# A change to a kernel

A Trainium2 kernel in Tile. Each change is traced through the code before it is run; then its result is given, and at the end why.

## The inputs

From the reference program:

~~~python
D_MODEL = 2048
BATCH = 1
SEQ = 256
DEPTH = 1
POOL_WIDTH = D_MODEL // 4
POOL_WINDOWS = (2, 4, 8, 16)
N_POOL_GROUPS = len(POOL_WINDOWS)
POOL_GROUP = POOL_WIDTH // N_POOL_GROUPS
RWKV_WIDTH = D_MODEL - POOL_WIDTH
HEAD_SIZE = 64
N_RWKV_HEADS = RWKV_WIDTH // HEAD_SIZE
DECAY_LORA = 64
AAA_LORA = 64
GATE_LORA = 224
RWKV_IN = 3 * RWKV_WIDTH + DECAY_LORA + AAA_LORA + GATE_LORA
IN_WIDTH = POOL_WIDTH + RWKV_IN
D_FF = 5632
MACARON_WEIGHT = 0.5
N_SUBLAYERS = 3
N_MOD = 3
NORM_EPS = 1e-6
LN_X_EPS = 1e-5 * HEAD_SIZE
kernel_name = 'hybrid_pool_rwkv7_macaron_block'
_drawn_inputs = setup_inputs
def setup_inputs(seed: int = 0) -> dict:
    key = jax.random.key(seed)
    ks = jax.random.split(key, 32)
    f32 = jnp.float32
    L, D = DEPTH, D_MODEL
    def nrm(k, shape, scale):
        return jax.random.normal(k, shape, f32) * scale
    return {
        'x': nrm(ks[0], (BATCH, SEQ, D), 1.0),
        'c': nrm(ks[1], (BATCH, D), 1.0),
        'w_ada': nrm(ks[2], (L, D, N_SUBLAYERS * N_MOD * D), 0.1 * D ** -0.5),
        'b_ada': nrm(ks[3], (L, N_SUBLAYERS * N_MOD * D), 0.02),
        'norm_pre': 1.0 + nrm(ks[4], (L, N_SUBLAYERS, D), 0.05),
        'norm_post': 1.0 + nrm(ks[5], (L, N_SUBLAYERS, D), 0.05),
        'ffn1_w_gate': nrm(ks[6], (L, D, D_FF), D ** -0.5),
        'ffn1_w_up': nrm(ks[7], (L, D, D_FF), D ** -0.5),
        'ffn1_w_down': nrm(ks[8], (L, D_FF, D), D_FF ** -0.5),
        'w_in': nrm(ks[9], (L, D, IN_WIDTH), D ** -0.5),
        'mu_shift': jax.random.uniform(ks[10], (L, RWKV_IN), f32, 0.0, 1.0),
        'pool_w': nrm(ks[11], (L, N_POOL_GROUPS, POOL_GROUP, POOL_GROUP), POOL_GROUP ** -0.5),
        'pool_scale': 1.0 + nrm(ks[12], (L, POOL_WIDTH), 0.1),
        'w0': jax.random.uniform(ks[13], (L, RWKV_WIDTH), f32, -6.0, 1.0),
        'w2': nrm(ks[14], (L, DECAY_LORA, RWKV_WIDTH), 0.1 * DECAY_LORA ** -0.5),
        'a0': nrm(ks[15], (L, RWKV_WIDTH), 0.1),
        'a2': nrm(ks[16], (L, AAA_LORA, RWKV_WIDTH), 0.5 * AAA_LORA ** -0.5),
        'g2': nrm(ks[17], (L, GATE_LORA, RWKV_WIDTH), GATE_LORA ** -0.5),
        'k_k': 0.85 + nrm(ks[18], (L, RWKV_WIDTH), 0.05),
        'k_a': 1.0 + nrm(ks[19], (L, RWKV_WIDTH), 0.05),
        'r_k': nrm(ks[20], (L, N_RWKV_HEADS, HEAD_SIZE), 0.1),
        'lnx_w': 1.0 + nrm(ks[21], (L, RWKV_WIDTH), 0.05),
        'lnx_b': nrm(ks[22], (L, RWKV_WIDTH), 0.02),
        'w_out': nrm(ks[23], (L, D, D), D ** -0.5),
        'ffn2_w_gate': nrm(ks[24], (L, D, D_FF), D ** -0.5),
        'ffn2_w_up': nrm(ks[25], (L, D, D_FF), D ** -0.5),
        'ffn2_w_down': nrm(ks[26], (L, D_FF, D), D_FF ** -0.5),
    }
def setup_inputs(seed=0):
    import zlib
    import numpy as np
    out = dict(_drawn_inputs(seed))
    spreads = {}
    factors = {'w2': 8.0, 'k_k': 2.977, 'lnx_b': 5.743}
    for name, (base, spread) in spreads.items():
        noise = np.random.default_rng([zlib.crc32(name.encode()), seed]).standard_normal(out[name].shape)
        drawn = base * np.exp(spread * noise) if base else spread * noise
        out[name] = jnp.asarray(drawn.astype(out[name].dtype))
    for name, factor in factors.items():
        out[name] = (out[name] * factor).astype(out[name].dtype)
    return out
~~~

## The kernel

This version passes the check below. Parts that the changes do not touch are left out, as marked.

~~~python
# ... lines 1 to 4 stand in the diff
import concourse.tile as tile
from concourse import mybir
from concourse.bass_utils import run_bass_kernel_spmd
F32 = mybir.dt.float32
F32R = mybir.dt.float32r
AF = mybir.ActivationFunctionType
ALU = mybir.AluOpType
PSUM = bass.MemoryType.PSUM
P = 128
T = 256
D = 2048
KD = D // P
DFF = 5632
EPS = 1e-6
LN_EPS = 1e-5 * 64
FF_GROUPS = (12, 12, 12, 8)
FF_OUTER = 6
# ... lines 22 to 28 left out
NC = T // C
B = 8
LEVEL0 = B.bit_length() - 1
LOG_DECAY = -float(np.exp(-0.5))
CONST_LAYOUT = (("ident", P), ("blocks", P), ("center", C), ("tri", P), ("gmask", P),
                ("lmask", 6 * C), ("eye", C), ("recip", 4 * 16),
                ("same", P), ("bmask", C // B), ("imask", B))
def constant_pack():
    p, f = np.arange(P)[:, None], np.arange(P)[None, :]
    q, j = p % C, np.arange(C)[None, :]
    same = (p // C == f // C).astype(np.float32)
    levels = []
    for i in range(6):
        s = 1 << i
        levels.append((q == j) | ((q // (2 * s) == j // (2 * s)) & (q % (2 * s) >= s) & (j % (2 * s) < s)))
    recip = np.concatenate([1.0 / np.minimum(np.arange(1, 17), w) for w in POOL_WINDOWS])
    parts = {
        "ident": p == f,
# ... lines 47 to 51 left out
        "eye": q == j,
        "recip": np.broadcast_to(recip, (P, 64)),
        "same": p // B == f // B,
        "bmask": q // B == np.arange(C // B)[None, :],
        "imask": q % B == np.arange(B)[None, :],
    }
    return np.ascontiguousarray(np.concatenate([parts[k].astype(np.float32) for k, _ in CONST_LAYOUT], 1))
class Block:
    def __init__(self, ctx, tc, I, out):
        self.ctx, self.tc, self.nc, self.I, self.out = ctx, tc, tc.nc, I, out
        pool = lambda name, bufs, **kw: ctx.enter_context(tc.tile_pool(name=name, bufs=bufs, **kw))
# ... lines 63 to 68 stand in the diff
        return f"{s}_{self.uid}"
    def tile(self, pool, shape, dt=F32, tag=None, **kw):
        return pool.tile(shape, dt, tag=tag, name=self.name(tag), **kw)
    def constants(self):
        nc, const = self.nc, self.const
        width = sum(w for _, w in CONST_LAYOUT)
        ct = self.tile(const, [P, width], tag="consts")
        nc.sync.dma_start(ct, self.I["consts"])
        at = 0
        for key, w in CONST_LAYOUT:
            setattr(self, key, ct[:, at:at + w])
            at += w
        self.ones = self.tile(const, [P, P], tag="ones")
        nc.vector.memset(self.ones, 1.0)
        self.eps = self.tile(const, [P, 1], tag="eps")
        nc.vector.memset(self.eps, EPS)
        self.ln_eps = self.tile(const, [P, 1], tag="ln_eps")
        nc.vector.memset(self.ln_eps, LN_EPS)
    def load_columns(self, groups):
# ... lines 88 to 90 left out
        for key, ap in groups:
            n = ap.shape[0] // P
            off = 0
            while off < n:
                take = min(n - off, P - used)
                cur.append((key, ap, off, take, used))
                used += take
                off += take
                if used == P:
                    sets.append((cur, used))
                    cur, used = [], 0
        if cur:
            sets.append((cur, used))
        with self.tc.tile_pool(name="psc", bufs=2, space=PSUM) as psc, \
                self.tc.tile_pool(name="stage", bufs=2) as stage:
            for si, (items, used) in enumerate(sets):
                st = self.tile(stage, [P, P], tag="stage")
                for key, ap, off, take, at in items:
                    nc.sync.dma_start(st[at:at + take, :],
                                      ap[off * P:(off + take) * P].rearrange("(n p) -> n p", p=P))
                ps = self.tile(psc, [P, P], tag="psc")
                nc.tensor.transpose(ps[:, :used], st[:used, :], self.ident[:used, :used])
                ct = self.tile(self.const, [P, P], tag=f"cols{si}")
                nc.vector.tensor_copy(ct[:, :used], ps[:, :used])
                for key, ap, off, take, at in items:
                    self.col.setdefault(key, []).append((off, take, ct, at))
                if any(it[0] == "a0" for it in items):
                    ng = self.tile(self.const, [P, P], tag=f"ng{si}")
                    nc.vector.tensor_scalar(ng[:, :used], ct[:, :used], -1.0, None, ALU.mult)
                    for key, ap, off, take, at in items:
                        self.col.setdefault("-" + key, []).append((off, take, ng, at))
# ... lines 122 to 127 left out
        for off, take, ct, at in self.col[key]:
# ... lines 129 to 132 left out
        for off, take, ct, at in self.col[key]:
# ... lines 134 to 136 left out
    def load(self, w, kt0, nkt, c0, nc_, tag="raw", bufs=None):
        raw = self.tile(self.raws, [P, nkt, nc_], tag=tag, **({"bufs": bufs} if bufs else {}))
        self.nc.sync.dma_start(
            raw, w[kt0 * P:(kt0 + nkt) * P, c0:c0 + nc_].rearrange("(k p) c -> p k c", p=P))
        return raw
    def split(self, raw):
        nc = self.nc
        shape = list(raw.shape)
        hi = self.tile(self.split_pool, shape, F32R, tag="hi")
        lo = self.tile(self.split_pool, shape, F32R, tag="lo")
        with self.tc.high_priority():
            nc.scalar.copy(hi, raw)
            nc.vector.tensor_tensor(lo, raw, hi.bitcast(F32), ALU.subtract)
        return hi, lo
    def mm3(self, ps, hi, lo, x, start, stop):
        nc = self.nc
        nc.tensor.matmul(ps, hi, x[:, 0, :], start=start, stop=False)
        nc.tensor.matmul(ps, hi, x[:, 1, :], start=False, stop=False)
        nc.tensor.matmul(ps, lo, x[:, 0, :], start=False, stop=stop)
    def ada_begin(self, order):
# ... lines 157 to 159 left out
        self.mod = self.tile(self.const, [P, 9, KD], tag="mod")
    def ada_step(self, psum):
# ... lines 162 to 166 left out
        if k4 == 0:
            self.acc = [self.tile(self.accs, [P, 512], tag="acc") for _ in cols]
        for half in range(2):
            raws = [self.load(self.I["w_ada"], 4 * k4 + 2 * half, 2, v * D + q * 512, 512, "ada", self.ada_bufs)
                    for v, q in cols]
            for i in range(2):
                k = 4 * k4 + 2 * half + i
                ck = self.csilu[:, k:k + 1]
                for raw, acc in zip(raws, self.acc):
                    if k == 0:
                        nc.vector.tensor_scalar(acc, raw[:, i, :], ck, None, ALU.mult)
                    else:
                        nc.vector.scalar_tensor_tensor(acc, raw[:, i, :], ck, acc, ALU.mult, ALU.add)
        if k4 == 3:
            for (v, q), acc in zip(cols, self.acc):
                ps = self.tile(psum, [P, 512], tag="mm")
                for j in range(4):
                    nc.tensor.transpose(ps[:, j * P:(j + 1) * P], acc[:, j * P:(j + 1) * P], self.ident)
                m = self.mod[:, v, 4 * q:4 * q + 4]
                nc.vector.tensor_reduce(m, ps.rearrange("p (j t) -> p j t", j=4), mybir.AxisListType.X, ALU.add)
                for a, n_, ap in self.columns("b_ada", v * KD + 4 * q, 4):
                    nc.vector.tensor_tensor(m[:, a:a + n_], m[:, a:a + n_], ap, ALU.add)
# ... lines 189 to 199 left out
    def ln_exp(self, *args, **kw):
        a = self.nc.scalar.activation(*args, **kw)
        self.tc.add_manual_dep(
            a.ins, self.table.ins.name,
            mybir.DependencyInfo(mybir.DependencyClass.NoSync, mybir.DependencyReason.DATA),
            reason="activation table")
        return a
    def rsqrt(self, out, x, v, tmp, scale, bias):
        nc = self.nc
        if x is not None:
            nc.vector.tensor_scalar(v, x, scale, bias, ALU.mult, ALU.add)
        self.ln_exp(out, v, AF.Ln)
        self.ln_exp(out, out, AF.Exp, scale=-0.5)
# ... lines 213 to 218 stand in the diff
        nc.vector.tensor_tensor(block[:, 0, :], block[:, 0, :], block[:, 1, :], ALU.add)
        nc.tensor.matmul(ps, self.ones, block[:, 0, :], start=first, stop=last)
# ... lines 221 to 227 stand in the diff
        for q in range(4):
            sq = self.work()
            self.nc.scalar.activation(sq, self.xT[:, 4 * q:4 * q + 4, :], AF.Square)
            self.sums(ps, sq, q == 0, q == 3)
# ... lines 232 to 238 stand in the diff
            nc.vector.scalar_tensor_tensor(gs[:, a:a + n], self.mod[:, 3 * s + 1, 4 * q + a:4 * q + a + n], 1.0, ap,
                                           ALU.add, ALU.mult)
# ... lines 241 to 253 stand in the diff
        for a, n, ap in self.columns("norm_post", s * KD, KD):
            nc.vector.scalar_tensor_tensor(g[:, a:a + n], self.mod[:, 3 * s + 2, a:a + n], 1.0, ap,
                                           ALU.add, ALU.mult)
# ... lines 257 to 287 stand in the diff
            nc.vector.tensor_tensor(t, r, szz, ALU.mult)
            nc.vector.scalar_tensor_tensor(t, sxz, 2.0, t, ALU.mult, ALU.add)
# ... lines 290 to 300 stand in the diff
            block(q)
            for i, (w, c0, n, outs, parts) in enumerate(loads):
                raw = self.load(w, 4 * q, 4, c0, n)
                tick(q, i)
                nk = min(4, piece // n)
                if parts is not None:
                    banks = [outs() for _ in range(n // (2 * P))]
                    row = [(i * P, banks[i // 2][:, i % 2, :], i % 2 == 0, i % 2 == 1) for i in range(n // P)]
                else:
                    row = outs
                for pc in range(0, 4, nk):
                    hi, lo = self.split(raw[:, pc:pc + nk, :])
                    for off, ps, first, last in row:
                        for k in range(nk):
                            kt = 4 * q + pc + k
                            cs = slice(off, off + P)
                            start, stop = (pc + k == 0, pc + k == 3) if parts is not None else (kt == 0, kt == KD - 1)
                            self.mm3(ps, hi[:, k, cs], lo[:, k, cs], self.hT[:, kt], first and start, last and stop)
                if parts is not None:
                    for i, ps in enumerate(banks):
                        part = parts[:, 2 * i:2 * i + 2, :]
                        if q == 0:
                            nc.scalar.copy(part, ps)
                        else:
                            nc.vector.tensor_tensor(part, part, ps, ALU.add)
    def ffn(self, wg, wu, wd, every, mm, actp, block, outer_tick, spill, post_begin):
        nc = self.nc
        chunk = 0
        def tick(more=True):
            nonlocal chunk
            chunk += 1
            if more and chunk % every == 0:
                self.ada_step(mm)
        def act(gate, up):
            nonlocal last
            s = self.tile(actp, [P, T], tag="silu", bufs=2)
            last = nc.scalar.activation(s, gate, AF.Silu)
            nc.vector.tensor_tensor(s, s, up, ALU.mult)
            a = self.tile(actp, [P, 2, T], F32R, tag="act")
            nc.scalar.copy(a[:, 0, :], s)
            nc.vector.tensor_tensor(a[:, 1, :], s, a[:, 0, :].bitcast(F32), ALU.subtract)
            acts.append(a)
        last = None
        acts = []
        pss = [[self.tile(mm, [P, 2, T], tag="mm") for _ in range(FF_OUTER // 2)] for _ in range(2)]
        pick = lambda which, f: pss[which][f // 2][:, f % 2, :]
        loads = []
        for f in range(0, FF_OUTER, 4):
            for which, w in enumerate((wg, wu)):
                n = min(4, FF_OUTER - f)
                loads.append((w, f * P, n * P, [(i * P, pick(which, f + i), i % 2 == 0, i % 2 == 1)
                                                for i in range(n)], None))
        for f in range(0, spill, 2):
            for which, w in enumerate((wg, wu)):
                part = 2 * f + 2 * which
                loads.append((w, (FF_OUTER + f) * P, 2 * P, lambda: self.tile(mm, [P, 2, T], tag="mm"),
                              self.yT[:, part:part + 2, :]))
        self.outer(loads, block, outer_tick, 1024)
        for f in range(FF_OUTER):
            act(pick(0, f), pick(1, f))
        for f in range(spill):
            at = 2 * (f - f % 2) + f % 2
            act(self.yT[:, at, :], self.yT[:, at + 2, :])
        f0 = 0
        for gi, n in enumerate(FF_GROUPS):
            for f in range(f0 if gi else FF_OUTER + spill, f0 + n, 2):
                pss = []
                for w in (wg, wu):
                    ps = [self.tile(mm, [P, 2, T], tag="mm")[:, 0, :] for _ in range(2)]
                    pss.append(ps)
                    for kc in range(2):
                        raw = self.load(w, 8 * kc, 8, f * P, 2 * P)
                        tick()
                        for pc in range(2):
                            hi, lo = self.split(raw[:, 4 * pc:4 * pc + 4, :])
                            for c in range(2):
                                for k in range(4):
                                    kt = 8 * kc + 4 * pc + k
                                    cs = slice(c * P, (c + 1) * P)
                                    self.mm3(ps[c], hi[:, k, cs], lo[:, k, cs], self.hT[:, kt],
# ... lines 381 to 410 stand in the diff
        nc = self.nc
        with self.tc.tile_pool(name="psx", bufs=4, space=PSUM) as psx:
            for tt in range(2):
                raw = self.load(self.I["x"], tt, 1, 0, D)[:, 0, :]
                for q in range(4):
                    ps = self.tile(psx, [P, 512], tag="psx")
                    for j in range(4):
                        nc.tensor.transpose(ps[:, j * P:(j + 1) * P], raw[:, (4 * q + j) * P:(4 * q + j + 1) * P],
# ... lines 419 to 457 stand in the diff
            self.ada_step(self.mm)
    def mixer(self, ctx):
        nc, tc, I = self.nc, self.tc, self.I
        pool = lambda name, bufs, **kw: ctx.enter_context(tc.tile_pool(name=name, bufs=bufs, **kw))
        self.chunks = 0
        self.mm = pool("mmx", 2, space=PSUM)
        self.pa = pool("pa", 1, space=PSUM)
# ... lines 465 to 470 stand in the diff
        xa = self.tile(self.w1, [P, T], tag="xa")
        xg = self.tile(self.w1, [P, 2, T], tag="xg")
        nc.vector.memset(xw[C:C + 1, :], 1.0)
        last = []
        def lora(i, ps):
            if i == 0:
                self.shift(xa, ps, "mu_shift", 36)
                last.append(nc.scalar.activation(xw[:C, :], xa[:C, :], AF.Tanh))
            else:
                key, j = (("mu_shift", 37), ("mu_tail", 0))[i - 1]
                t = self.tile(self.small, [P, T], tag="t1", bufs=4)
                self.shift(t, ps, key, j)
                last.append(nc.scalar.activation(xg[:, i - 1, :], t, AF.Sigmoid))
        state, rkv = {}, {}
        def take(which, j, ps):
            t = self.tile(self.w2p, [P, T], tag="rkv"[which], bufs=4)
            self.shift(t, ps, "mu_shift", which * NP + j)
            rkv[j, which] = t
        def stage(n):
            if n - 2 in state:
                self.rwkv_b(n - 2, state[n - 2])
            if n - 1 in state:
                self.rwkv_m(n - 1, state[n - 1])
        bank = lambda tag: self.tile(self.pa, [P, 2, T], tag=tag)
        banks = [bank(t) for t in ("sa", "ga", "pb", "zb", "sb")]
        loads = [(w_in, lora0, 352, [(0, banks[0][:, 0, :], True, False), (P, banks[0][:, 1, :], False, True),
                                     (352 - P, banks[1][:, 0, :], True, True)], None)]
# ... lines 498 to 504 stand in the diff
        self.xw, self.xa, self.xg = xw, xa, xg
        for i in range(2):
            for which in range(3):
                take(which, i, banks[2 + which][:, i, :])
        for g in range(NP // 2):
            lw = self.load_lora(g)
            if g:
                for which in range(3):
                    self.dense(w_in, POOL_WIDTH + which * R + g * 2 * P, 2, self.hT,
                               lambda i, ps: take(which, 2 * g + i, ps))
            for i in range(2):
                j = 2 * g + i
                stage(j)
                state[j] = self.rwkv_a(j, *(rkv[j, w] for w in range(3)), lw, i)
        stage(NP)
        stage(NP + 1)
        for h in range(2):
            self.dense(w_in, h * 2 * P, 2, self.hT, lambda i, ps: self.pool_branch(2 * h + i, ps))
        for k in range(KD):
            y = self.yT[:, k, :]
            nc.scalar.copy(self.hT[:, k, 0, :], y)
# ... lines 526 to 536 stand in the diff
        PAD = 16
        pw = self.tile(self.w2p, [P, P], tag="pool_w", bufs=1)
        nc.sync.dma_start(pw, self.I["pool_w"][i])
        work = self.tile(self.w2p, [P, 2, NC, P], tag="G", bufs=3).rearrange("p a c t -> p (a c t)")
        u, *s = [work[:, n * (PAD + T):(n + 1) * (PAD + T)] for n in range(3)]
        for t in [u] + s:
            nc.vector.memset(t[:, :PAD], 0.0)
        nc.scalar.copy(u[:, PAD:], ps)
        cur, step = u, 1
        while step < win:
            nxt = s[0] if cur is not s[0] else s[1]
            nc.vector.tensor_tensor(nxt[:, PAD:], cur[:, PAD:], cur[:, PAD - step:PAD + T - step], ALU.add)
            cur, step = nxt, 2 * step
        pooled = s[0] if cur is not s[0] else s[1]
        head, rest = slice(PAD, PAD + 16), slice(PAD + 16, PAD + T)
        nc.vector.scalar_tensor_tensor(pooled[:, rest], cur[:, rest], 1.0 / win, u[:, rest], ALU.mult, ALU.subtract)
        nc.vector.tensor_tensor(pooled[:, head], cur[:, head], self.recip[:, i * 16:(i + 1) * 16], ALU.mult)
# ... lines 554 to 556 left out
        nc.scalar.activation(self.yT[:, i, :], po, AF.Copy, scale=self.column("pool_scale", i))
    def load_lora(self, g):
        nc, I = self.nc, self.I
        cs = slice(g * 2 * P, (g + 1) * 2 * P)
        w2 = self.tile(self.w2p, [C + 1, 2 * P], tag="lw2")
        a2 = self.tile(self.w2p, [P, 2 * P], tag="la2")
        g2 = self.tile(self.w2p, [P, 2, 2 * P], tag="lg2")
        nc.sync.dma_start(w2[:C, :], I["w2"][:, cs])
        nc.sync.dma_start(w2[C:C + 1, :], I["w0"][cs].rearrange("(n p) -> n p", n=1))
        nc.sync.dma_start(a2[C:, :], I["a2"][:, cs])
        nc.sync.dma_start(g2[:, 0, :], I["g2"][:P, cs])
        nc.vector.memset(g2[:32, 1, :], 0.0)
        nc.sync.dma_start(g2[32:, 1, :], I["g2"][P:, cs])
        return w2, a2, g2
    def rwkv_a(self, j, r, k, v, lw, i):
        nc = self.nc
        w2, a2, g2 = lw
        cs = slice(i * P, (i + 1) * P)
        hs = (slice(0, C), slice(C, P))
        t1 = lambda: self.tile(self.small, [P, T], tag="t1", bufs=4)
# ... lines 577 to 579 left out
        ps = sa()
        for tt in range(2):
            nc.tensor.matmul(ps[:, tt * P:(tt + 1) * P], self.xw[:, tt * P:(tt + 1) * P], w2[:, cs],
                             start=True, stop=True)
        nc.tensor.matmul(ps[:, T:], a2[C:, cs], self.xa[C:, :], start=True, stop=True)
        e = self.tile(self.w2p, [P, 2 * T], tag="sig", bufs=1)
        self.ln_exp(e[:, :T], ps[:, :T], AF.Exp, scale=-1.0)
        self.ln_exp(e[:, T:], ps[:, T:], AF.Exp, scale=-1.0, bias=self.column("-a0", j))
        self.ln_exp(e, e, AF.Ln, bias=1.0)
        self.ln_exp(e, e, AF.Exp, scale=-1.0)
# ... lines 590 to 592 left out
        nc.scalar.activation(sq, k, AF.Square, scale=k_k)
        ps = sa()
        L, ns = ps[:, :T], ps[:, T:]
        for tt in range(2):
# ... lines 597 to 602 left out
        self.ln_exp(Wi, L, AF.Exp, scale=-1.0)
# ... lines 604 to 609 left out
        nc.scalar.activation(kp, a, AF.Identity, bias=self.column("1-k_a", j), scale=self.column("k_a", j))
# ... lines 611 to 620 left out
        G = self.tile(self.w2p, [P, 2, NC, P], tag="G", bufs=3)
# ... lines 622 to 634 left out
        ps = sa()[:, :T]
        nc.tensor.matmul(ps, self.blocks, rk, start=True, stop=True)
# ... lines 637 to 639 left out
    def rwkv_m(self, j, st):
# ... lines 641 to 645 left out
        zb = lambda: self.tile(self.pa, [P, 512], tag="zb")
# ... lines 647 to 657 left out
        ps = pb()[:, :NC * B * B]
        nc.tensor.matmul(ps, self.same, dg.rearrange("p c s t -> p (c s t)"), start=True, stop=True)
        ps = ps.rearrange("p (c s t) -> p c s t", c=NC, s=B)
        x = self.tile(self.w1, [P, NC, B], tag="x")
        nc.vector.tensor_copy(x, self.imask.unsqueeze(1).broadcast_to([P, NC, B]))
        for s_ in range(B - 1):
            n = B - 1 - s_
            tmp = self.tile(self.w1, [P, NC, B], tag="xt")
# ... lines 666 to 670 left out
        ps = ch(pb()[:, :T])
# ... lines 672 to 695 left out
        ps = pb()[:, :NC * H].rearrange("p (c t) -> p c t", c=NC)
# ... lines 697 to 701 left out
        ps = zb()[:, :NC * H].rearrange("p (c t) -> p c t", c=NC)
# ... lines 703 to 708 left out
        ps = ch(pb()[:, :T])
# ... lines 710 to 720 left out
        ps = zb().rearrange("p (c t) -> p c t", c=NC)
# ... lines 722 to 725 left out
    def rwkv_b(self, j, st):
# ... lines 727 to 729 left out
        sb = lambda n: self.tile(self.pa, [P, 512], tag="sb")[:, :n]
        t2 = lambda: self.tile(self.w2p, [P, T], tag="t2", bufs=3)
        yp = self.tile(self.pa, [P, 512], tag="y")[:, :T]
        for c in range(NC):
            ps = sb(C)
            for h in range(2):
                q = hs[1 - h] if c == 0 else slice(0, P)
                nc.tensor.matmul(ps[hs[h]], G[q, h, c, :C], S0[q, c, h, :], start=True, stop=True)
            rh = self.tile(self.w2p, [P, C], tag="rh")
            nc.scalar.copy(rh, ps)
            ps = sb(C)
            for h in range(2):
                nc.tensor.matmul(ps[hs[h]], X[hs[h], c], rh[hs[h]], start=True, stop=True)
            nc.scalar.copy(SV[hs[0], c, 0, :], ps[hs[0]])
            nc.vector.tensor_copy(SV[hs[1], c, 1, :], ps[hs[1]])
            if c < NC - 1:
                ps = sb(C)
                for h in range(2):
                    nc.tensor.matmul(ps[hs[h]], bt[:, c, hs[h]], SV[:, c, h, :], start=True, stop=True)
                for h in range(2):
                    if c == 0:
                        nc.scalar.copy(S0[hs[h], 1, h, :], ps[hs[h]])
                    else:
                        nc.vector.scalar_tensor_tensor(S0[hs[h], c + 1, h, :], S0[hs[h], c, h, :],
                                                       W[hs[h], c, :], ps[hs[h]], ALU.mult, ALU.add)
            ts = slice(c * C, (c + 1) * C)
# ... lines 756 to 760 left out
        nc.scalar.activation(sq, yp, AF.Square)
        ps = sb(T)
        nc.tensor.matmul(ps, self.blocks, sq, start=True, stop=True)
        var, inv = t2(), t2()
        self.rsqrt(inv, ps, var, sq, 1.0 / C, LN_EPS)
        nc.vector.scalar_tensor_tensor(inv, yp, self.column("lnx_w", j), inv, ALU.mult, ALU.mult)
        nc.vector.scalar_tensor_tensor(inv, inv, self.column("lnx_b", j), st["bv"], ALU.add, ALU.add)
        ps = sb(T)
        for kt in range(2):
            nc.tensor.matmul(ps, st["g2"][:, kt, st["cs"]], self.xg[:, kt, :], start=kt == 0, stop=kt == 1)
        nc.vector.tensor_tensor(self.yT[:, 4 + j, :], inv, ps, ALU.mult)
    def vectors(self):
        I = self.I
        return [("norm_pre", I["norm_pre"]), ("norm_post", I["norm_post"]), ("c", I["c"]),
                ("pool_scale", I["pool_scale"]), ("k_k", I["k_k"]),
                ("b_ada", I["b_ada"]), ("a0", I["a0"]), ("k_a", I["k_a"]), ("r_k", I["r_k"]),
                ("lnx_w", I["lnx_w"]), ("lnx_b", I["lnx_b"]), ("mu_shift", I["mu_shift"][:38 * P]),
                ("mu_tail", I["mu_shift"][RWKV_IN - P:])]
    def begin(self):
        nc = self.nc
        self.xT = self.tile(self.big, [P, KD, T], tag="xT")
        self.yT = self.tile(self.big, [P, KD, T], tag="yT")
        self.hT = self.tile(self.big, [P, KD, 2, T], F32R, tag="hT")
        self.load_columns(self.vectors())
        self.csilu = self.tile(self.const, [P, KD], tag="csilu")
        for a, n, ap in self.columns("c", 0, KD):
            self.use_ln_exp([nc.scalar.activation(self.csilu[:, a:a + n], ap, AF.Silu)])
        self.load_x()
    def phase(self, ctx, raws, split, ada_bufs):
        tc = self.tc
# ... lines 791 to 807 stand in the diff
                    self.ada_step(mm)
                self.pre_block(0, q)
            def outer_tick(q, i):
                if i % 2 == 0 and q < 3:
                    self.ada_step(mm)
            self.ffn(I["ffn1_w_gate"], I["ffn1_w_up"], I["ffn1_w_down"], 3, mm, actp, block, outer_tick, FF_SPILL,
                     lambda banks: (self.ada_finish(5, mm), self.post_begin(0, 0.5, banks)))
            self.post_end(True)
        with ExitStack() as ph:
            self.phase(ph, 2, 4, 2)
# ... lines 818 to 831 stand in the diff
FLAT = {"c", "b_ada", "norm_pre", "norm_post", "mu_shift", "pool_scale", "w0", "a0", "k_k", "k_a", "r_k",
        "lnx_w", "lnx_b"}
def host_layout(inputs):
    arrays = {}
    for n in NAMES:
        a = np.asarray(inputs[n])[0]
        arrays[n] = np.ascontiguousarray(a.reshape(-1) if n in FLAT else a)
    arrays["consts"] = constant_pack()
    return arrays
def kernel(**inputs):
    arrays = host_layout(inputs)
    nc = bacc.Bacc("TRN2", target_bir_lowering=False, num_devices=1)
    I = {n: nc.dram_tensor(f"in_{n}_dram", a.shape, F32, kind="ExternalInput").ap() for n, a in arrays.items()}
    out = nc.dram_tensor("out_0_dram", (T, D), F32, kind="ExternalOutput").ap()
    with tile.TileContext(nc) as tc, ExitStack() as ctx:
        Block(ctx, tc, I, out).run()
    r = run_bass_kernel_spmd(nc, [{f"in_{n}_dram": a for n, a in arrays.items()}], core_ids=[0])
    return np.asarray(r.results[0]["out_0_dram"]).reshape(1, T, D)
~~~

## The check

Each version is built for the chip and then run in the instruction-level simulator with its race detector on. The run must end, and the outputs must be finite and agree with the reference within bounds. A version can fail by a data race, a semaphore race, a deadlock, NaN or inf, wrong values, a read of memory that it has not written, or a refusal by the build. The simulator fills memory that was never written with NaN and refuses most reads of bytes that still belong to an earlier tile. Tile gives a tile its slot at its first write; tiles of one tag take their slots in the order in which the code first writes them, while other ready work may be reordered; a deadlock over slots is found when the kernel is built. The race detector takes semaphore waits and drains, with what follows from them, as order. Queue order serves between TensorE's matmuls and transposes, except in the row-tile case below; on another engine it does not order a compute instruction's write after an earlier compute instruction's read, whatever the distance. It also counts as data races, when nothing orders them, two engines on one PSUM bank and 32-partition quadrant, reads included; two matmuls from different row tiles of one tiling mode into one bank and quadrant; and two Pool instructions in which different Q7 cores both read or both write the same 16 partitions, the cores being counted from each operand's start partition. A wait on an engine's compute instruction covers its earlier compute instructions. Most reads of SBUF or PSUM bytes last written under another tensor's name are refused, padding included.

## Change 1, to the kernel above

~~~diff
--- before.py
+++ after.py
@@ -1,4 +1,5 @@
 from contextlib import ExitStack
+from itertools import cycle
 import numpy as np
 import concourse.bacc as bacc
 import concourse.bass as bass
@@ -63,6 +64,7 @@
         self.const = pool("const", 1)
         self.big = pool("big", 1)
         self.accs = pool("accs", 2)
+        self.small = pool("small", 2)
         self.uid = 0
     def name(self, s):
         self.uid += 1
@@ -213,6 +215,14 @@
         nc.scalar.activation(tmp, out, AF.Square)
         nc.vector.scalar_tensor_tensor(tmp, v, -0.5, tmp, ALU.mult, ALU.mult)
         nc.vector.scalar_tensor_tensor(out, tmp, 1.5, out, ALU.add, ALU.mult)
+    def rsqrt_now(self, out, x, v, tmp, scale, bias):
+        nc = self.nc
+        self.ln_exp(out, x, AF.Ln, scale=scale, bias=bias)
+        nc.vector.tensor_scalar(v, x, -0.5 * scale, -0.5 * EPS, ALU.mult, ALU.add)
+        self.ln_exp(out, out, AF.Exp, scale=-0.5)
+        nc.vector.tensor_tensor(tmp, v, out, ALU.mult)
+        nc.vector.tensor_tensor(tmp, tmp, out, ALU.mult)
+        nc.vector.scalar_tensor_tensor(out, tmp, 1.5, out, ALU.add, ALU.mult)
     def sums(self, ps, block, first, last):
         nc = self.nc
         nc.vector.tensor_tensor(block[:, :2, :], block[:, :2, :], block[:, 2:, :], ALU.add)
@@ -221,7 +231,7 @@
     def rstd(self, ss, key):
         r = self.tile(self.const, [P, T], tag=key)
         v, tmp = (self.tile(self.small, [P, T], tag="t1", bufs=4) for _ in range(2))
-        self.rsqrt(r, ss, v, tmp, 1.0 / D, EPS)
+        self.rsqrt_now(r, ss, v, tmp, 1.0 / D, self.eps)
         return r
     def pre_begin(self, psum):
         ps = self.tile(psum, [P, 512], tag="mm")[:, :T]
@@ -232,7 +242,7 @@
         self.sxx = self.tile(self.const, [P, T], tag="sxx")
         self.nc.scalar.copy(self.sxx, ps)
         self.pre_r = self.rstd(self.sxx, "rpre")
-    def pre_block(self, s, q):
+    def pre_block(self, s, q, n=4):
         nc = self.nc
         gs = self.tile(self.small, [P, 4], tag="gs")
         for a, n, ap in self.columns("norm_pre", s * KD + 4 * q, 4):
@@ -241,13 +251,19 @@
         t = self.work()
         for i in range(4):
             nc.scalar.activation(t[:, i, :], self.xT[:, 4 * q + i, :], AF.Copy, scale=gs[:, i:i + 1])
-        nc.vector.tensor_tensor(t, t, self.pre_r.unsqueeze(1).broadcast_to([P, 4, T]), ALU.mult)
         for i in range(4):
+            if i % n == 0:
+                nc.vector.tensor_tensor(t[:, i:i + n, :], t[:, i:i + n, :],
+                                        self.pre_r.unsqueeze(1).broadcast_to([P, n, T]), ALU.mult)
             k = 4 * q + i
             sh = self.mod[:, 3 * s, k:k + 1]
             nc.scalar.activation(self.hT[:, k, 0, :], t[:, i, :], AF.Identity, bias=sh)
             nc.vector.scalar_tensor_tensor(self.hT[:, k, 1, :], t[:, i, :], sh, self.hT[:, k, 0, :].bitcast(F32),
                                            ALU.add, ALU.subtract)
+    def next_block(self, s, q):
+        n = 4 if q else 1
+        self.post_update(q, n)
+        self.pre_block(s, q, n)
     def post_begin(self, s, weight, banks):
         nc = self.nc
         g = self.tile(self.small, [P, KD], tag="gpost")
@@ -257,31 +273,51 @@
         if weight != 1.0:
             nc.vector.tensor_scalar(g, g, weight, None, ALU.mult)
         self.post_g, self.post_s = g, banks
+    def post_sums(self, tiles, first=False, last=False):
+        for ps, t in zip(self.post_s, tiles):
+            self.nc.tensor.matmul(ps, self.ones, t, start=first, stop=last)
     def post_block(self, q):
         nc = self.nc
-        n = 1 if q == 3 else 4
-        for k in range(4 * q, 4 * q + 4, n):
-            y, x = self.yT[:, k:k + n, :], self.xT[:, k:k + n, :]
-            first, last = k == 0, k == KD - n
-            for i in range(3):
-                if i == 1:
-                    for j in range(n):
-                        nc.scalar.activation(y[:, j, :], y[:, j, :], AF.Copy, scale=self.post_g[:, k + j:k + j + 1])
-                    if len(self.post_s) == 1:
-                        break
-                w = self.work()[:, :n, :]
-                if i == 1:
-                    nc.vector.tensor_tensor(w, x, y, ALU.mult)
-                else:
-                    nc.scalar.activation(w, y, AF.Square)
-                ps = self.post_s[i]
-                if n == 4:
-                    self.sums(ps, w, first, False)
-                else:
-                    nc.tensor.matmul(ps, self.ones, w[:, 0, :], start=False, stop=last)
+        qs = slice(4 * q, 4 * q + 4)
+        y, x = self.yT[:, qs, :], self.xT[:, qs, :]
+        tiles = []
+        for i in range(len(self.post_s)):
+            w = self.work()
+            if i == 1:
+                nc.vector.tensor_tensor(w, x, y, ALU.mult)
+            else:
+                nc.scalar.activation(w, y, AF.Square)
+            if i == 0:
+                for j in range(4):
+                    nc.scalar.activation(y[:, j, :], y[:, j, :], AF.Copy, scale=self.post_g[:, 4 * q + j:4 * q + j + 1])
+            t = self.sum()
+            nc.vector.tensor_tensor(w[:, :2, :], w[:, :2, :], w[:, 2:, :], ALU.add)
+            nc.vector.tensor_tensor(t, w[:, 0, :], w[:, 1, :], ALU.add)
+            tiles.append(t)
+        return lambda: self.post_sums(tiles, first=q == 0)
+    def post_tile(self, k, y=None):
+        nc = self.nc
+        g = self.post_g[:, k:k + 1]
+        if y is None:
+            y = self.yT[:, k, :]
+        tiles = [self.sum() for _ in self.post_s]
+        nc.scalar.activation(tiles[0], y, AF.Square)
+        if len(tiles) > 1:
+            nc.vector.scalar_tensor_tensor(tiles[1], y, g, self.xT[:, k, :], ALU.mult, ALU.mult)
+            nc.scalar.activation(tiles[2], y, AF.Square, scale=g)
+        nc.scalar.activation(self.yT[:, k, :], y, AF.Copy, scale=g)
+        return tiles
+    def post_last(self, third, fourth):
+        for i, ps in enumerate(self.post_s):
+            self.nc.tensor.matmul(ps, self.ones, third[i], start=False, stop=False)
+            self.nc.tensor.matmul(ps, self.ones, fourth[i], start=False, stop=True)
+    def post_pair(self, a, b):
+        for t, u in zip(a, b):
+            self.nc.vector.tensor_tensor(t, t, u, ALU.add)
+        return a
     def post_end(self, more):
         nc = self.nc
-        r = self.rstd(self.post_s[0], "rpost")
+        r = self.rpost = self.rstd(self.post_s[0], "rpost")
         if more:
             sxz, szz = self.post_s[1:]
             t = self.tile(self.small, [P, T], tag="t1", bufs=4)
@@ -290,11 +326,15 @@
             nc.vector.tensor_tensor(t, t, r, ALU.mult)
             nc.vector.tensor_tensor(self.sxx, self.sxx, t, ALU.add)
             self.pre_r = self.rstd(self.sxx, "rpre")
-        rb = r.unsqueeze(1).broadcast_to([P, 4, T])
-        for q in range(4):
-            qs = slice(4 * q, 4 * q + 4)
-            nc.vector.tensor_tensor(self.yT[:, qs, :], self.yT[:, qs, :], rb, ALU.mult)
-            nc.vector.tensor_tensor(self.xT[:, qs, :], self.xT[:, qs, :], self.yT[:, qs, :], ALU.add)
+    def post_update(self, q, n):
+        nc = self.nc
+        for op in (ALU.mult, ALU.add):
+            for k in range(4 * q, 4 * q + 4, n):
+                y, x = self.yT[:, k:k + n, :], self.xT[:, k:k + n, :]
+                if op == ALU.mult:
+                    nc.vector.tensor_tensor(y, y, self.rpost.unsqueeze(1).broadcast_to([P, n, T]), op)
+                else:
+                    nc.vector.tensor_tensor(x, x, y, op)
     def outer(self, loads, block, tick, piece):
         nc = self.nc
         for q in range(4):
@@ -381,30 +421,50 @@
                                              kt == 0, kt == KD - 1)
                 for c in range(2):
                     act(pss[0][c], pss[1][c])
-            if gi == len(FF_GROUPS) - 1:
+            final = gi == len(FF_GROUPS) - 1
+            pending = lambda: None
+            if final:
                 self.use_ln_exp([last])
                 post_begin([self.tile(mm, [P, 512], tag="mm")[:, :T] for _ in range(3)])
             for cb in range(4):
                 ps = [self.tile(mm, [P, 2, T], tag="mm")[:, 0, :] for _ in range(4)]
-                for kc in range(n // 4):
-                    raw = self.load(wd, f0 + 4 * kc, 4, cb * 512, 512)
-                    tick(gi < len(FF_GROUPS) - 1)
-                    for pc in range(2):
-                        hi, lo = self.split(raw[:, 2 * pc:2 * pc + 2, :])
-                        for c in range(4):
-                            for k in range(2):
-                                kt = 4 * kc + 2 * pc + k
-                                cs = slice(c * P, (c + 1) * P)
-                                self.mm3(ps[c], hi[:, k, cs], lo[:, k, cs], acts[kt],
-                                         kt == 0, kt == n - 1)
-                for c in range(4):
+                def take(c):
                     y = self.yT[:, 4 * cb + c, :]
                     if gi == 0:
                         nc.vector.tensor_copy(y, ps[c])
                     else:
                         nc.vector.tensor_tensor(y, y, ps[c], ALU.add)
-                if gi == len(FF_GROUPS) - 1:
-                    self.post_block(cb)
+                done = []
+                for kc in range(n // 4):
+                    raw = self.load(wd, f0 + 4 * kc, 4, cb * 512, 512)
+                    tick(not final)
+                    end = final and cb == 3 and kc == n // 4 - 1
+                    parts = [(pc, self.split(raw[:, 2 * pc:2 * pc + 2, :])) for pc in range(2)]
+                    for group in ([parts] * 4 if end else [[p] for p in parts]):
+                        for c in ([len(done)] if end else range(4)):
+                            for pc, (hi, lo) in group:
+                                for k in range(2):
+                                    kt = 4 * kc + 2 * pc + k
+                                    cs = slice(c * P, (c + 1) * P)
+                                    self.mm3(ps[c], hi[:, k, cs], lo[:, k, cs], acts[kt],
+                                             kt == 0, kt == n - 1)
+                        if end:
+                            if c == 2:
+                                self.post_sums(done[0])
+                            take(c)
+                            done.append(self.post_tile(4 * cb + c))
+                            if c == 1:
+                                done[0] = self.post_pair(*done)
+                pending()
+                if not final:
+                    for c in range(4):
+                        take(c)
+                elif cb < 3:
+                    for c in range(4):
+                        take(c)
+                    pending = self.post_block(cb)
+                else:
+                    self.post_last(done[2], done[3])
             f0 += n
             acts = []
     def load_x(self):
@@ -419,39 +479,57 @@
                                             self.ident)
                     nc.vector.tensor_copy(self.xT[:, 4 * q:4 * q + 4, tt * P:(tt + 1) * P],
                                           ps.rearrange("p (j t) -> p j t", j=4))
-    def store_x(self):
-        nc = self.nc
-        with self.tc.tile_pool(name="psx2", bufs=4, space=PSUM) as psx:
-            outs = [self.tile(self.raws, [P, D], tag="raw") for _ in range(2)]
-            for q in range(4):
-                for tt in range(2):
-                    ps = self.tile(psx, [P, 512], tag="psx")
-                    for j in range(4):
-                        nc.tensor.transpose(ps[:, j * P:(j + 1) * P],
-                                            self.xT[:, 4 * q + j, tt * P:(tt + 1) * P], self.ident)
-                    o = outs[tt][:, q * 512:(q + 1) * 512]
-                    nc.scalar.copy(o, ps)
-                    nc.sync.dma_start(self.out[tt * P:(tt + 1) * P, q * 512:(q + 1) * 512], o)
+    def store_x(self, mm):
+        nc = self.nc
+        outs = [self.tile(self.raws, [P, D], tag="raw") for _ in range(2)]
+        for q in range(4):
+            self.post_update(q, 2)
+            for tt in range(2):
+                ps = self.tile(mm, [P, 512], tag="mm")
+                for j in range(4):
+                    nc.tensor.transpose(ps[:, j * P:(j + 1) * P],
+                                        self.xT[:, 4 * q + j, tt * P:(tt + 1) * P], self.ident)
+                o = outs[tt][:, q * 512:(q + 1) * 512]
+                nc.scalar.copy(o, ps)
+                nc.sync.dma_start(self.out[tt * P:(tt + 1) * P, q * 512:(q + 1) * 512], o)
     def shift(self, out, ps, key, i):
         nc = self.nc
         nc.scalar.activation(out, ps, AF.Copy, scale=self.column("1-" + key, i))
         nc.vector.scalar_tensor_tensor(out[:, 1:], ps[:, :T - 1], self.column(key, i), out[:, 1:],
                                        ALU.mult, ALU.add)
-    def dense(self, w, c0, n, x, cb):
-        ps = self.tile(self.mm, [P, 2, T], tag="mm")
+    def dense(self, w, c0, n, x, cb, mid=lambda: None, banks=None):
+        if banks is None:
+            both = self.tile(self.mm, [P, 2, T], tag="mm")
+            ps = [both[:, c, :] for c in range(n)]
+        else:
+            ps = banks
         for kc in range(2):
             raw = self.load(w, 8 * kc, 8, c0, n * P)
             self.tick()
+            if kc:
+                mid()
+            tail = []
             for pc in range(4):
-                hi, lo = self.split(raw[:, 2 * pc:2 * pc + 2, :])
+                parts = self.split(raw[:, 2 * pc:2 * pc + 2, :])
+                if banks is not None and kc == 1 and pc >= 2:
+                    tail.append((pc, parts))
+                    continue
                 for c in range(n):
-                    for k in range(2):
-                        kt = 8 * kc + 2 * pc + k
-                        cs = slice(c * P, (c + 1) * P)
-                        self.mm3(ps[:, c, :], hi[:, k, cs], lo[:, k, cs], x[:, kt], kt == 0 and c == 0,
-                                 kt == KD - 1 and c == n - 1)
-        for c in range(n):
-            cb(c, ps[:, c, :])
+                    self.dense_piece(ps, x, kc, pc, parts, c, banks is not None, n)
+            for c in range(n if tail else 0):
+                for pc, parts in tail:
+                    self.dense_piece(ps, x, kc, pc, parts, c, True, n)
+                cb(c, ps[c])
+        if banks is None:
+            for c in range(n):
+                cb(c, ps[c])
+    def dense_piece(self, ps, x, kc, pc, parts, c, own, n):
+        hi, lo = parts
+        for k in range(2):
+            kt = 8 * kc + 2 * pc + k
+            cs = slice(c * P, (c + 1) * P)
+            self.mm3(ps[c], hi[:, k, cs], lo[:, k, cs], x[:, kt], kt == 0 and (own or c == 0),
+                     kt == KD - 1 and (own or c == n - 1))
     def tick(self):
         self.chunks += 1
         if self.chunks % 4 == 0 and self.ada_pos < 8 * 8:
@@ -465,6 +543,8 @@
         self.w1 = pool("w1", 1)
         self.w2p = pool("w2p", 2)
         self.work = lambda: self.tile(self.w2p, [P, 4, T], tag="G", bufs=3)
+        tags = cycle("rkv")
+        self.sum = lambda: self.tile(self.w2p, [P, T], tag=next(tags), bufs=4)
         w_in = I["w_in"]
         lora0 = POOL_WIDTH + 3 * R
         xw = self.tile(self.w1, [C + 1, T], tag="xw")
@@ -498,7 +578,7 @@
         for which in range(3):
             loads.append((w_in, POOL_WIDTH + which * R, 2 * P,
                           [(i * P, banks[2 + which][:, i, :], i == 0, i == 1) for i in range(2)], None))
-        self.outer(loads, lambda q: self.pre_block(1, q), lambda q, i: self.tick(), 512)
+        self.outer(loads, lambda q: self.next_block(1, q), lambda q, i: self.tick(), 512)
         for i in range(3):
             lora(i, banks[i // 2][:, i % 2, :])
         self.use_ln_exp(last)
@@ -526,11 +606,20 @@
             nc.vector.tensor_tensor(self.hT[:, k, 1, :], y, self.hT[:, k, 0, :].bitcast(F32), ALU.subtract)
         self.ada_finish(8, self.mm)
         self.post_begin(1, 1.0, [bank(t)[:, 0, :] for t in ("sa", "ga", "pb")])
-        for q in range(8):
+        pending = lambda: None
+        done = []
+        def tail(i, ps):
+            done.append(self.post_tile(KD - 2 + i, ps))
+        for q in range(7):
             self.dense(I["w_out"], q * 2 * P, 2, self.hT,
-                       lambda i, ps: nc.scalar.copy(self.yT[:, 2 * q + i, :], ps))
+                       lambda i, ps: nc.scalar.copy(self.yT[:, 2 * q + i, :], ps), pending)
+            pending = lambda: None
             if q % 2:
-                self.post_block(q // 2)
+                pending = self.post_block(q // 2)
+        pair = self.post_pair(*[self.post_tile(KD - 4 + i) for i in range(2)])
+        self.dense(I["w_out"], 7 * 2 * P, 2, self.hT, tail, lambda: self.post_sums(pair),
+                   [bank(t)[:, 0, :] for t in ("zb", "sb")])
+        self.post_last(*done)
         self.post_end(True)
     def pool_branch(self, i, ps):
         nc, win = self.nc, POOL_WINDOWS[i]
@@ -791,17 +880,20 @@
         self.ada_bufs = ada_bufs
         self.raws = ctx.enter_context(tc.tile_pool(name=self.name("raws"), bufs=raws))
         self.split_pool = ctx.enter_context(tc.tile_pool(name=self.name("split"), bufs=split))
-        self.small = ctx.enter_context(tc.tile_pool(name=self.name("small"), bufs=2))
-        self.work = lambda: self.tile(self.small, [P, 4, T], tag="work", bufs=2)
+    def work_pool(self, ctx):
+        pool = ctx.enter_context(self.tc.tile_pool(name=self.name("work"), bufs=2))
+        self.work = lambda: self.tile(pool, [P, 4, T], tag="work")
+        self.sum = lambda: self.tile(pool, [P, T], tag="sum", bufs=6)
     def run(self):
         I, tc = self.I, self.tc
         self.constants()
         with ExitStack() as ph:
             self.phase(ph, 4, 4, 4)
+            self.work_pool(ph)
             self.begin()
             self.ada_begin((1, 0, 2, 4, 3, 5, 7, 6, 8))
             mm = ph.enter_context(tc.tile_pool(name="mm1", bufs=8, space=PSUM))
-            actp = ph.enter_context(tc.tile_pool(name="act1", bufs=15))
+            actp = ph.enter_context(tc.tile_pool(name="act1", bufs=14))
             self.pre_begin(mm)
             def block(q):
                 while self.ada_pos < 4 * (q + 1):
@@ -818,14 +910,13 @@
             self.mixer(ph)
         with ExitStack() as ph:
             self.phase(ph, 4, 4, 4)
+            self.work_pool(ph)
             mm = ph.enter_context(tc.tile_pool(name="mm2", bufs=8, space=PSUM))
-            actp = ph.enter_context(tc.tile_pool(name="act2", bufs=15))
-            self.ffn(I["ffn2_w_gate"], I["ffn2_w_up"], I["ffn2_w_down"], 12, mm, actp, lambda q: self.pre_block(2, q), lambda q, i: None, 0,
+            actp = ph.enter_context(tc.tile_pool(name="act2", bufs=14))
+            self.ffn(I["ffn2_w_gate"], I["ffn2_w_up"], I["ffn2_w_down"], 12, mm, actp, lambda q: self.next_block(2, q), lambda q, i: None, 0,
                      lambda banks: (self.ada_finish(9, mm), self.post_begin(2, 0.5, banks[:1])))
             self.post_end(False)
-        with ExitStack() as ph:
-            self.phase(ph, 4, 4, 4)
-            self.store_x()
+            self.store_x(mm)
 NAMES = ("x", "c", "w_ada", "b_ada", "norm_pre", "norm_post", "ffn1_w_gate", "ffn1_w_up", "ffn1_w_down",
          "w_in", "mu_shift", "pool_w", "pool_scale", "w0", "w2", "a0", "a2", "g2", "k_k", "k_a", "r_k",
          "lnx_w", "lnx_b", "w_out", "ffn2_w_gate", "ffn2_w_up", "ffn2_w_down")
~~~

### Trace

1. The hunks in diff order.
   - Import of `cycle`.
   - `small` becomes a kernel-long pool.
   - `rsqrt_now` is added, and `rstd` uses it with `self.eps`.
   - `pre_block` takes a width `n`; `next_block` joins `post_update` and `pre_block`.
   - `post_block` now writes tiles from `self.sum()` and returns a lambda holding the TensorE sums. `post_sums`, `post_tile`, `post_last` and `post_pair` are new.
   - `post_end` loses its update loop, which moves to `post_update`.
   - The `ffn` down projection gets `pending`, `done`, `end` and a c-major order for the last chunk.
   - `store_x` takes `mm` and updates as it goes.
   - `dense` gets `mid`, `banks` and a tail order.
   - The mixer's `self.sum` cycles tags r, k, v with `bufs=4`; its output projection defers sums.
   - `work_pool` gives `work` 2 slots and `sum` 6 slots; `act` goes from 15 to 14.

2. `rsqrt_now`. `v = x * (-0.5*scale) - 0.5*EPS` is -0.5 times the variance plus eps. `out` becomes exp(-0.5 ln(scale*x+eps)), `tmp = v*out*out`, and `(tmp+1.5)*out` is one Newton step. The bias is a [P,1] tile that `constants` memsets before any use. The input may be a PSUM bank, read once per instruction. The values hold.

3. `pre_block` and `next_block`. With q=0, n=1: the line `for a, n, ap in self.columns(...)` sets `n` anew, to 4, before the loop over i tests it. With n=4 it multiplies the whole block at i=0. `post_update(q, n)` scales yT by `self.rpost` and then adds it to xT, over the same four tiles, before `pre_block` reads xT. `self.rpost` is set by `post_end`, which ran before. Each k is updated once: the mixer's `outer` calls q=0..3, ffn2's does the same, and `store_x` loops over q=0..3. In ffn1 `spill` parts are added to yT in its outer phase, but in ffn2 spill is 0, so there yT still holds the mixer's output until the group-0 `tensor_copy`. The mixer's first yT writes follow its `outer`. These close.

4. `post_block` in ffn1, with three banks: `self.post_begin(0, 0.5, banks)` receives all three. Does i=0 square the unscaled y, then scale it, before i=1 and i=2 read it? Yes: the four Copy activations stand inside the `if i == 0` branch. Sums are x*gy and (gy)^2, as before. Each call first-writes three `sum` tiles, one per i.

5. The `sum` slots in ffn1, whose tag has `bufs=6`. The final group has n=8, so `n // 4` is 2 chunks per cb.
   - cb=0: `pending()` is the empty lambda; then `post_block(0)` writes sum tiles 1-3.
   - cb=1: `pending()` issues block 0's matmuls, which read 1-3; `post_block(1)` writes 4-6.
   - cb=2: `pending()` reads 4-6; `post_block(2)` writes 7-9 in the slots of 1-3, already read by earlier code.
   - cb=3: 7-9 are still unread, and `pending` is their reader.

6. PSUM for the same span. `post_s` tiles take `mm` slots at their first write, which is the `pending()` of cb=1. By then cb=0 and cb=1 have first-written four tiles each, eight in all, and the three slots come from cb=0's tiles, which `take` has read. cb=2's four tiles use the remaining slot and those of cb=1 as `take` releases them. No cycle arises there.

7. cb=3, kc=1: `end` is true and `group` runs over `[parts] * 4`, with c equal to `len(done)`, 0 to 3. At c=0, `take(0)` and `post_tile(12)` first-write sum tiles 10-12, in the slots of 4-6. All six slots are now occupied: 7-9 and 10-12.

8. At c=1, `post_tile(13)` calls `tiles = [self.sum() for _ in self.post_s]` and first-writes 13-15. Which slots can they take?
   - Tiles 10-12 are `done[0]`; `self.post_pair(*done)` still adds 13-15 into them, and `self.post_sums(done[0])` at c=2 reads them. They cannot be free before 13-15 exist.
   - Tiles 7-9 are free only after `pending()` has read them. In the code `pending()` stands after the whole `kc` loop, so for cb=3 it comes after c=0..3.

9. Can the scheduler move cb=2's deferred matmuls ahead and break the wait? They are `matmul(ps, self.ones, t, start=first, stop=last)` into `post_s[i]`. The c=2 call `self.post_sums(done[0])` issues earlier in the code a matmul into the same `post_s[i]`. Tile records write-after-write dependences from the access history in code order, so `pending`'s matmul into a bank follows that of `done[0]` into it. It is not ready work that may pass.

10. The chain therefore closes. Tile 13's first write (`activation(tiles[0], y, AF.Square)`) waits for the release of one of 7-9. For any i, that release waits for the pending matmul into `post_s[i]`. That waits for the `done[0][i]` matmul into the same bank, which waits for the `post_pair` add of `done[1][i]`, which is 13, 14 or 15. With i=0, tile 7's release needs tile 13. Tiles 14 and 15 may not be first-written before 13 under one tag, so releasing 8 or 9 first is closed as well. All three ways return to tile 13. The loop exists on every schedule.

11. ffn2 passes `banks[:1]`, so each call takes one sum tile: three blocks and four `post_tile` calls make seven first writes over six slots, and the seventh takes block 0's slot, long read. No cycle there; the fault belongs to three banks.

12. The mixer has three banks but four slots on each of r, k, v, one tile per tag per call. Its `pending` goes in as `mid`, run at kc=1 of the next `dense`. `post_block(2)` ends q=5 and its sums run in q=6. `post_tile(12)` and `post_tile(13)` follow, and the pair's matmuls run as `mid` of q=7 before the tail. Per tag, the fifth write needs block 0 (read in q=2), the sixth block 1 (q=4), the seventh block 2 (q=6). All readers precede, so this closes, unlike ffn1.

13. The remaining places. `dense` with `banks` gives each column its own bank ("zb", "sb"), with `start` at kt=0 and `stop` at kt=15, and the tail order runs pc 2 and 3 for each c; at most two split pairs are held. `post_last` closes the sums with `stop=True`. The four held `hi`/`lo` pairs in ffn1 allow `parts` of two. `store_x` uses "raw" tiles of 8 KiB per partition, no larger than `load`'s pieces. Growth per ffn phase is 6 KiB for `sum` less 2 KiB for one `act` slot; the total cannot be formed from the printed lines.

14. Weighing. The only fault found is the slot cycle on `sum` in ffn1's last column block: six slots, nine tiles needed together with the reader of the oldest three placed last and pinned behind the newest by the shared `post_s` bank. It is certain on every schedule and is met when the kernel is built. The forecast is a deadlock over slots.

Verdict before the run: it deadlocks (chance of passing: 4 in 100).

### Result

The version deadlocked.

~~~text
DeadlockException: Deadlock detected!
Tile gs_1328_10032 (needed by I-10033, InstTensorScalarPtr from kernel.py::249) is waiting for a slot of tag 'gs' of pool 'small' (bufs=2); all of that tag's slots are held by gs_1266_9638, gs_1296_9828.
Tile x_1567_11275 (needed by I-11276, InstTensorCopy from kernel.py::751) is waiting for a slot of tag 'x' of pool 'w1' (bufs=1); all of that tag's slots are held by x_1424_10525.
Tile hi_1278_9710 (needed by I-9712, InstTensorCopy from kernel.py::150) is waiting for a slot of tag 'hi' of pool 'split_1257' (bufs=4); all of that tag's slots are held by hi_1269_9656, hi_1271_9669, hi_1273_9682, hi_1275_9695.
Tile sum_1240_9513 (needed by I-9516, InstActivation from kernel.py::304) is waiting for a slot of tag 'sum' of pool 'work_7' (bufs=6); all of that tag's slots are held by sum_1218_9395, sum_1220_9400, sum_1222_9405, sum_1237_9493, sum_1238_9494, sum_1239_9495.
Tile raw_1287_9776 (needed by I-9777, InstDMACopy from kernel.py::141) is waiting for a slot of tag 'raw' of pool 'raws_1256' (bufs=2); all of that tag's slots are held by raw_1277_9708, raw_1282_9742.
Tile ada_1354_10182 (needed by I-10183, InstDMACopy from kernel.py::141) is waiting for a slot of tag 'ada' of pool 'raws_1256' (bufs=2); all of that tag's slots are held by ada_1352_10174, ada_1353_10176.
Tile acc_1350_10172 (needed by I-10178, InstTensorScalarPtr from kernel.py::179) is waiting for a slot of tag 'acc' of pool 'accs' (bufs=2); all of that tag's slots are held by acc_1108_8558, acc_1109_8559.
If the tiles on a line above must be live at the same time, raise bufs= for their tag or give some of them another tag.
  line 937, in kernel: with tile.TileContext(nc) as tc, ExitStack() as ctx:
~~~

## Trying a fix

Steps 8 to 10 found it: `sum_1240_9513` waits at line 304, while the six slots hold 1218, 1220, 1222 from `post_block(2)` and 1237 to 1239 from `post_tile(12)`. The deferred reader must stand before the `end` block's `post_sums(done[0])`; a flush there supplies that.

~~~diff
--- before.py
+++ after.py
@@ -441,4 +441,7 @@
                     end = final and cb == 3 and kc == n // 4 - 1
                     parts = [(pc, self.split(raw[:, 2 * pc:2 * pc + 2, :])) for pc in range(2)]
+                    if end:
+                        pending()
+                        pending = lambda: None
                     for group in ([parts] * 4 if end else [[p] for p in parts]):
                         for c in ([len(done)] if end else range(4)):
~~~

Block 2's sums now precede tiles 10 to 12, so 13 to 15 take the slots of 7 to 9. The pair add frees 13 to 15 for 16 to 18, and `post_sums(done[0])` frees 10 to 12 for 19 to 21: six slots suffice. The reset avoids adding block 2 twice, and no `mm` first write moves. The remaining risk is a fault hidden in the mixer or ffn2, or SBUF space, whose total cannot be formed; the traced counts close. Chance of passing: 88 in 100.

The patched version passed the check.

The run confirms that the build orders the patched version and that it passes the check; it was not run on a chip. The patch cures the fault. It gives up deferring block 2's sums past the last chunk's products. The cause's "must stand before" is too strong: `bufs=9` for `sum` would also break the loop, if the space allows. No other printed place needs mending.

## Why change 1 failed

The rule comes from the check's statement: a tile takes its slot at its first write, and tiles of one tag are first written in code order. So a tile's last reader may not depend on a newer tile that needs its slot. Before the change `post_block` issued its own sums: each `work` tile had its reader in the code before later calls wrote further tiles of its tag, so nothing was held past its block.

On a chip. The build stops while the instructions are being ordered, so no program exists and nothing reaches a chip.

The trace in hindsight. The forecast was right. Step 10 decided it, on the counts of steps 5, 7 and 8. Step 6 rests partly on left-out lines: `self.ada_finish(5, mm)` comes before the first writes of the `post_s` tiles, and its body is not printed; the message lists no `mm` tile among the waiters. Steps 11 and 12 cleared `ffn2` and the mixer. The patched version keeps the mixer's lines as they were and gives `ffn2` only the same moved `pending()`, and it passes. Its pass also settles the space total that step 13 left open.

To carry over. When a change defers the readers of a tag's tiles, count first writes against `bufs` up to the place in the code where the deferred reader is issued. Check too whether that reader is pinned, through a shared accumulation bank, behind an instruction that needs a newer tile of the same tag.
